# Software-pipelining the state-space scan: double-buffered state tile, in-place scan, lagged output matmuls, and a moved gains load

A Trainium2 kernel in raw Bass, reviewed for correctness before it was run.

## The reference

~~~python
import math
import jax, jax.numpy as jnp
from jax import lax
import numpy as np
D_MODEL = 2048
BATCH = 1
SEQ = 256
DEPTH = 1
N_MEM = 256
EPS = 1e-6
MIX_WIDTH = D_MODEL
ATTN_WIDTH = MIX_WIDTH // 2
SSM_WIDTH = MIX_WIDTH - ATTN_WIDTH
DIFF_HEADS = 8
DIFF_VDIM = ATTN_WIDTH // DIFF_HEADS
DIFF_QKDIM = DIFF_VDIM // 2
ROT_DIM = DIFF_QKDIM // 4
ROPE_THETA = 500000.0
Q_BLOCK = 128
IN_COLS = 3 * ATTN_WIDTH + SSM_WIDTH
SSM_GROUP = 16
SSM_GROUPS = SSM_WIDTH // SSM_GROUP
SSM_STATE = 64
DT_MIN = 0.001
DT_MAX = 0.1
XATTN_HEADS = 4
XATTN_HEAD_DIM = 128
XATTN_WIDTH = XATTN_HEADS * XATTN_HEAD_DIM
PEER_HEADS = 8
PEER_KEYS = 128
PEER_EXPERTS = PEER_KEYS * PEER_KEYS
PEER_QDIM = 256
PEER_TOPK = 16
PEER_CHUNK = 128
kernel_name = 'hymba_diffattn_s5_peer_block'
def rmsnorm(x, g):
    xf = x.astype(jnp.float32)
    y = xf * lax.rsqrt(jnp.mean(xf * xf, axis=-1, keepdims=True) + EPS)
    return (y * g.astype(jnp.float32)).astype(x.dtype)
def rope_tables(positions):
    freqs = ROPE_THETA ** (-jnp.arange(0, ROT_DIM, 2, dtype=jnp.float32) / ROT_DIM)
    ang = positions.astype(jnp.float32)[..., None] * freqs
    return jnp.cos(ang)[:, :, None, None, :], jnp.sin(ang)[:, :, None, None, :]
def partial_rope(t, cos, sin):
    half = ROT_DIM // 2
    r1, r2, rest = t[..., :half], t[..., half:ROT_DIM], t[..., ROT_DIM:]
    c, s = cos.astype(t.dtype), sin.astype(t.dtype)
    return jnp.concatenate([r1 * c - r2 * s, r1 * s + r2 * c, rest], axis=-1)
def diff_attention(q, k, v, lam):
    B, S, H, _, d = q.shape
    nblk = S // Q_BLOCK
    scale = DIFF_QKDIM ** -0.5
    qb = q.reshape(B, nblk, Q_BLOCK, H, 2, d).transpose(1, 0, 2, 3, 4, 5)
    k_idx = jnp.arange(S)
    def one_block(args):
        qblk, bi = args
        s = jnp.einsum('bqhcd,bkhcd->bhcqk', qblk, k).astype(jnp.float32) * scale
        q_idx = bi * Q_BLOCK + jnp.arange(Q_BLOCK)
        mask = k_idx[None, :] <= q_idx[:, None]
        p = jax.nn.softmax(jnp.where(mask, s, -jnp.inf), axis=-1)
        a = p[:, :, 0] - lam * p[:, :, 1]
        return jnp.einsum('bhqk,bkhe->bqhe', a.astype(v.dtype), v)
    out = lax.map(one_block, (qb, jnp.arange(nblk)))
    return out.transpose(1, 0, 2, 3, 4).reshape(B, S, H, v.shape[-1])
def s5_ssm(u, a_re, a_im, log_dt, b_re, b_im, c_re, c_im, d_skip):
    f32 = jnp.float32
    dt = jnp.exp(log_dt.astype(f32))[:, None]
    lre, lim = a_re.astype(f32), a_im.astype(f32)
    mag = jnp.exp(lre * dt)
    ang = lim * dt
    ab_re, ab_im = mag * jnp.cos(ang), mag * jnp.sin(ang)
    den = lre * lre + lim * lim
    f_re = ((ab_re - 1.0) * lre + ab_im * lim) / den
    f_im = (ab_im * lre - (ab_re - 1.0) * lim) / den
    br, bim = b_re.astype(f32), b_im.astype(f32)
    bb_re = f_re[..., None] * br - f_im[..., None] * bim
    bb_im = f_re[..., None] * bim + f_im[..., None] * br
    uf = u.astype(f32)
    bu_re = jnp.einsum('bsgh,gph->bsgp', uf, bb_re)
    bu_im = jnp.einsum('bsgh,gph->bsgp', uf, bb_im)
    S = u.shape[1]
    a_full_re = jnp.broadcast_to(ab_re, (1, S) + ab_re.shape)
    a_full_im = jnp.broadcast_to(ab_im, (1, S) + ab_im.shape)
    def combine(e1, e2):
        a1r, a1i, b1r, b1i = e1
        a2r, a2i, b2r, b2i = e2
        return (a2r * a1r - a2i * a1i,
                a2r * a1i + a2i * a1r,
                a2r * b1r - a2i * b1i + b2r,
                a2r * b1i + a2i * b1r + b2i)
    _, _, xr, xi = lax.associative_scan(combine, (a_full_re, a_full_im, bu_re, bu_im), axis=1)
    y = (jnp.einsum('bsgp,ghp->bsgh', xr, c_re.astype(f32))
         - jnp.einsum('bsgp,ghp->bsgh', xi, c_im.astype(f32))
         + d_skip.astype(f32) * uf)
    return y.astype(u.dtype)
def cross_attention(h, mem, wq, wkv, wo):
    B, S, _ = h.shape
    M = mem.shape[1]
    q = (h @ wq).reshape(B, S, XATTN_HEADS, XATTN_HEAD_DIM)
    kv = (mem @ wkv).reshape(M, B, 2, XATTN_HEADS, XATTN_HEAD_DIM) if False else (mem @ wkv).reshape(B, M, 2, XATTN_HEADS, XATTN_HEAD_DIM)
    k, v = kv[:, :, 0], kv[:, :, 1]
    s = jnp.einsum('bshd,bmhd->bhsm', q, k).astype(jnp.float32) * XATTN_HEAD_DIM ** -0.5
    p = jax.nn.softmax(s, axis=-1).astype(h.dtype)
    o = jnp.einsum('bhsm,bmhd->bshd', p, v).reshape(B, S, XATTN_WIDTH)
    return o @ wo
def peer(h, wq, sub_k1, sub_k2, u_tab, v_tab):
    B, S, D = h.shape
    half = PEER_QDIM // 2
    q = (h @ wq).reshape(B, S, PEER_HEADS, PEER_QDIM)
    s1 = jnp.einsum('bshd,hnd->bshn', q[..., :half], sub_k1).astype(jnp.float32)
    s2 = jnp.einsum('bshd,hnd->bshn', q[..., half:], sub_k2).astype(jnp.float32)
    t1, i1 = lax.top_k(s1, PEER_TOPK)
    t2, i2 = lax.top_k(s2, PEER_TOPK)
    cand = (t1[..., :, None] + t2[..., None, :]).reshape(B, S, PEER_HEADS, PEER_TOPK * PEER_TOPK)
    ts, ic = lax.top_k(cand, PEER_TOPK)
    e1 = jnp.take_along_axis(i1, ic // PEER_TOPK, axis=-1)
    e2 = jnp.take_along_axis(i2, ic % PEER_TOPK, axis=-1)
    experts = e1 * PEER_KEYS + e2
    gates = jax.nn.softmax(ts, axis=-1).astype(h.dtype)
    nc = (B * S) // PEER_CHUNK
    E = PEER_HEADS * PEER_TOPK
    hx = h.reshape(nc, PEER_CHUNK, D)
    ex = experts.reshape(nc, PEER_CHUNK, E)
    gt = gates.reshape(nc, PEER_CHUNK, E)
    def chunk(args):
        xc, ec, gc = args
        act = jnp.einsum('cd,ced->ce', xc, u_tab[ec])
        w = gc * jax.nn.gelu(act, approximate=False)
        return jnp.einsum('ce,ced->cd', w, v_tab[ec])
    return lax.map(chunk, (hx, ex, gt)).reshape(B, S, D)
def setup_inputs(seed: int = 0) -> dict:
    key = jax.random.key(seed)
    ks = iter(jax.random.split(key, 48))
    L, D, f32 = DEPTH, D_MODEL, jnp.float32
    def nrm(shape, scale):
        return jax.random.normal(next(ks), shape, f32) * scale
    def gain(shape):
        return 1.0 + 0.05 * jax.random.normal(next(ks), shape, f32)
    x = nrm((BATCH, SEQ, D), 1.0)
    mem = nrm((BATCH, N_MEM, D), 1.0)
    positions = (jax.random.randint(next(ks), (BATCH, 1), 0, 4096, dtype=jnp.int32)
                 + jnp.arange(SEQ, dtype=jnp.int32)[None, :])
    G, P, Hc = SSM_GROUPS, SSM_STATE, SSM_GROUP
    n = jnp.arange(P, dtype=f32)
    ssm_a_re = -0.5 * jnp.exp(0.02 * jax.random.normal(next(ks), (L, G, P), f32))
    ssm_a_im = math.pi * n + 0.02 * jax.random.normal(next(ks), (L, G, P), f32)
    ssm_log_dt = math.log(DT_MIN) + jax.random.uniform(next(ks), (L, G), f32) * (math.log(DT_MAX) - math.log(DT_MIN))
    return {
        'x': x,
        'mem': mem,
        'positions': positions,
        'mix_norm_g': gain((L, D)),
        'w_in': nrm((L, D, IN_COLS), D ** -0.5),
        'lam_q1': nrm((L, DIFF_QKDIM), 0.1),
        'lam_k1': nrm((L, DIFF_QKDIM), 0.1),
        'lam_q2': nrm((L, DIFF_QKDIM), 0.1),
        'lam_k2': nrm((L, DIFF_QKDIM), 0.1),
        'attn_head_g': gain((L, DIFF_VDIM)),
        'ssm_a_re': ssm_a_re,
        'ssm_a_im': ssm_a_im,
        'ssm_log_dt': ssm_log_dt,
        'ssm_b_re': nrm((L, G, P, Hc), (2 * Hc) ** -0.5),
        'ssm_b_im': nrm((L, G, P, Hc), (2 * Hc) ** -0.5),
        'ssm_c_re': nrm((L, G, Hc, P), (2 * P) ** -0.5),
        'ssm_c_im': nrm((L, G, Hc, P), (2 * P) ** -0.5),
        'ssm_d': nrm((L, G, Hc), 1.0),
        'glu_w': nrm((L, SSM_WIDTH, SSM_WIDTH), SSM_WIDTH ** -0.5),
        'glu_b': nrm((L, SSM_WIDTH), 0.01),
        'ssm_out_g': gain((L, SSM_WIDTH)),
        'w_out': nrm((L, MIX_WIDTH, D), MIX_WIDTH ** -0.5),
        'xattn_norm_g': gain((L, D)),
        'mem_norm_g': gain((L, D)),
        'xattn_wq': nrm((L, D, XATTN_WIDTH), D ** -0.5),
        'xattn_wkv': nrm((L, D, 2 * XATTN_WIDTH), D ** -0.5),
        'xattn_wo': nrm((L, XATTN_WIDTH, D), XATTN_WIDTH ** -0.5),
        'ffn_norm_g': gain((L, D)),
        'peer_wq': nrm((L, D, PEER_HEADS * PEER_QDIM), D ** -0.5),
        'peer_k1': nrm((L, PEER_HEADS, PEER_KEYS, PEER_QDIM // 2), (PEER_QDIM // 2) ** -0.5),
        'peer_k2': nrm((L, PEER_HEADS, PEER_KEYS, PEER_QDIM // 2), (PEER_QDIM // 2) ** -0.5),
        'peer_u': nrm((L, PEER_EXPERTS, D), D ** -0.5),
        'peer_v': nrm((L, PEER_EXPERTS, D), 0.5),
        'final_norm_g': gain((D,)),
    }
def reference(x, mem, positions, mix_norm_g, w_in, lam_q1, lam_k1, lam_q2, lam_k2,
              attn_head_g, ssm_a_re, ssm_a_im, ssm_log_dt, ssm_b_re, ssm_b_im,
              ssm_c_re, ssm_c_im, ssm_d, glu_w, glu_b, ssm_out_g, w_out,
              xattn_norm_g, mem_norm_g, xattn_wq, xattn_wkv, xattn_wo, ffn_norm_g,
              peer_wq, peer_k1, peer_k2, peer_u, peer_v, final_norm_g):
    B, S, D = x.shape
    cos, sin = rope_tables(positions)
    h = x
    for l in range(DEPTH):
        lam_init = 0.8 - 0.6 * math.exp(-0.3 * l)
        xn = rmsnorm(h, mix_norm_g[l])
        z = xn @ w_in[l]
        q = z[..., :ATTN_WIDTH].reshape(B, S, DIFF_HEADS, 2, DIFF_QKDIM)
        k = z[..., ATTN_WIDTH:2 * ATTN_WIDTH].reshape(B, S, DIFF_HEADS, 2, DIFF_QKDIM)
        v = z[..., 2 * ATTN_WIDTH:3 * ATTN_WIDTH].reshape(B, S, DIFF_HEADS, DIFF_VDIM)
        u = z[..., 3 * ATTN_WIDTH:].reshape(B, S, SSM_GROUPS, SSM_GROUP)
        q = partial_rope(q, cos, sin)
        k = partial_rope(k, cos, sin)
        lam = (jnp.exp(jnp.sum(lam_q1[l].astype(jnp.float32) * lam_k1[l].astype(jnp.float32)))
               - jnp.exp(jnp.sum(lam_q2[l].astype(jnp.float32) * lam_k2[l].astype(jnp.float32)))
               + lam_init)
        att = diff_attention(q, k, v, lam)
        att = (rmsnorm(att, attn_head_g[l]) * (1.0 - lam_init)).reshape(B, S, ATTN_WIDTH)
        y = s5_ssm(u, ssm_a_re[l], ssm_a_im[l], ssm_log_dt[l], ssm_b_re[l], ssm_b_im[l],
                   ssm_c_re[l], ssm_c_im[l], ssm_d[l]).reshape(B, S, SSM_WIDTH)
        g = jax.nn.gelu(y, approximate=False)
        g = g * jax.nn.sigmoid(g @ glu_w[l] + glu_b[l])
        ssm_out = rmsnorm(g, ssm_out_g[l])
        h = h + jnp.concatenate([att, ssm_out], axis=-1) @ w_out[l]
        hn = rmsnorm(h, xattn_norm_g[l])
        mn = rmsnorm(mem, mem_norm_g[l])
        h = h + cross_attention(hn, mn, xattn_wq[l], xattn_wkv[l], xattn_wo[l])
        h = h + peer(rmsnorm(h, ffn_norm_g[l]), peer_wq[l], peer_k1[l], peer_k2[l],
                     peer_u[l], peer_v[l])
    return rmsnorm(h, final_norm_g)
_drawn_inputs = setup_inputs
def setup_inputs(seed=0):
    import zlib
    import numpy as np
    out = dict(_drawn_inputs(seed))
    spreads = {}
    factors = {'lam_k1': 4.825,
     'lam_q2': 5.149,
     'ssm_a_re': 8.0,
     'glu_b': 5.98,
     'xattn_norm_g': 4.171,
     'mem_norm_g': 3.662}
    for name, (base, spread) in spreads.items():
        noise = np.random.default_rng([zlib.crc32(name.encode()), seed]).standard_normal(out[name].shape)
        drawn = base * np.exp(spread * noise) if base else spread * noise
        out[name] = __import__('jax').numpy.asarray(drawn.astype(out[name].dtype))
    for name, factor in factors.items():
        out[name] = (out[name] * factor).astype(out[name].dtype)
    return out
~~~

## The kernel before

This version passed the check below.

Parts that the change does not touch are left out, as marked.

~~~python
import math
from contextlib import ExitStack
import concourse.bass as bass
from concourse import mybir
F32 = mybir.dt.float32
F32R = mybir.dt.float32r
I32 = mybir.dt.int32
U32 = mybir.dt.uint32
BF16 = mybir.dt.bfloat16
ALU = mybir.AluOpType
ACT = mybir.ActivationFunctionType
AX = mybir.AxisListType
P = 128
D = 2048
S = 256
NT = S // P
DC = D // P
HEADS = 8
ATT = 1024
QK = 64
SSM_W = 1024
SSM_C = SSM_W // P
NBLK = 32
XH = 4
XW = 512
PH = 8
KEYS = 128
TOPK = 16
EPS = 1e-6
LAM_INIT = 0.8 - 0.6 * math.exp(-0.3 * 0)
TWO_PI = 2 * math.pi
PI_IN = 3.1415925
# ... lines 33 to 35 left out
ROUND = 1.5 * 2 ** 23
ROUND15 = 1.5 * 2 ** 8
NEG = -1e30
ROPE = [500000.0 ** (-j / 16.0) for j in range(0, 16, 2)]
# ... lines 40 to 48 left out
END = V0 + KEYS
UA = 32
POOL_UNITS = U0 + UA
PICKS_AT = [13, 26]
SLOTS = 4
CST = 18
QKV_ORDER = [0, 2, 1, 3, 4, 5]
STEPS = 4 * 24
ZERO_AT = 46
TABLES_AT = 10
BLOCK_EVERY = 3
BLOCKS_BEFORE = [-(-4 * n // BLOCK_EVERY) for n in range(25)]
HALF_AT = [STEPS // 3, 2 * STEPS // 3]
ROPE_AT, QKT_AT, S0_AT, S1_AT, MAX_AT, EXP_AT, COMB_AT, AT_AT = 1, 5, 11, 13, 18, 19, 23, 27
WO_ORDER = [0, 1, 4, 5, 2, 3, 6, 7] + list(range(8, 16))
assert BLOCKS_BEFORE[24] == NBLK
GELU_AT = [min(n for n in range(25) if BLOCKS_BEFORE[n] >= 4 * j + 4) + 2 for j in range(6)] + [23]
NAT_AT = {6: range(4), 9: range(4, 8)}
GROUPS = NBLK // 4
class Banks:
    def __init__(self):
        self.uses = [0] * 8
        self.at = {}
        self.unit = {}
    def add(self, name, bank, unit=None):
        self.at[name] = (bank, self.uses[bank])
        self.uses[bank] += 1
# ... lines 76 to 147 left out
def hymba_peer(nc, T):
    ctx = ExitStack()
    with ctx:
# ... lines 151 to 153 left out
        def sem(name):
            return ctx.enter_context(nc.semaphore(name))
# ... lines 156 to 160 left out
        H = at("H", 64, [P, NT, D])
# ... lines 162 to 173 left out
        maskd = sm("maskd", [P, 2, P])
        gains = sm("gains", [P, 4, DC])
        g_att = sm("g_att", [P, 1])
        g_att8 = sm("g_att8", [P, 1])
# ... lines 178 to 190 left out
        k = 84.25
        prm = at("prm", k, [P, 20, NBLK])
        k += 2.5
        st_max = at("st_max", k, [P, 32])
# ... lines 195 to 218 left out
        meml = at("meml", 136, [P, DC, S], F32R)
        XT2h = at("XT2h", 128, [P, DC, S], F32R)
        XT2l = at("XT2l", 144, [P, DC, S], F32R)
        att_n = at("att_n", 136, [P, NT, ATT])
        vnat = at("vnat", 144, [P, NT, ATT])
        junk = at("junk", 176, [P, D], BF16)
        hjunk = at("hjunk", 87.5, [P, P], BF16)
        BW = at("BW", 152, [P, 2, SSM_C, P])
        CW = at("CW", 160, [P, NBLK, 2, 32])
        yT = uT
        tab = [at(f"tab{i}", o, [P, 2, S]) for i, o in enumerate((176, 178, 190, 192))]
        tgrp = at("tgrp", 128, [P, 2, 2, 4, S])
        phF = at("phF", 168, [P, 2, 4, S])
        m1 = at("m1", 180, [P, 2, S])
        m2 = at("m2", 182, [P, 2, S])
        wmod = at("wmod", 184, [P, 2, S])
        sst = at("sst", 186, [P, 2, S])
        xst = at("xst", 188, [P, 2, S])
        phA = at("phA", 180, [P, 4, S])
        phR = at("phR", 184, [P, 4, S])
        kxT = at("kxT", 194, [P, XH, S])
        vx = at("vx", 198, [P, NT, XW])
        iota_t = at("iota_t", 202, [P, S])
        zero = at("zero", 203, [P, 512])
        diag = at("diag", 205, [P, NT, P])
        Rb = at("Rb", 206, [P, S])
        braw = at("braw", 180, [P, 2, SSM_C, 64])
        craw = at("craw", 184, [P, 2, NBLK, 16])
        ctmp = at("ctmp", 188, [P, 2, NBLK, 16])
        gTh = at("gTh", 152, [P, SSM_C, S], F32R)
        gTl = at("gTl", 160, [P, SSM_C, S], F32R)
        sqb = at("sqb", 176, [P, SSM_C, S])
        qxT = at("qxT", 88, [P, XH, S])
# ... lines 252 to 288 left out
        ps = [ctx.enter_context(nc.psum_tensor(f"ps{i}", [P, 512], F32)) for i in range(8)]
        ACTS = nc.dram_tensor("acts_dram", (KEYS, P, S), F32, kind="Internal").ap()
        TABD = nc.dram_tensor("tables_dram", (GROUPS, P, 2, 4, S), F32, kind="Internal").ap()
        GD = nc.dram_tensor("gates_dram", (KEYS * P * S, 1), F32, kind="Internal").ap()
# ... lines 293 to 297 left out
        s_small = sem("s_small")
        s_gain = sem("s_gain")
        s_bc = sem("s_bc")
        s_mem = sems("s_mem", 4)
# ... lines 302 to 316 left out
        s_hc = sem("s_hc")
        s_dve = sem("s_dve")
        s_act = sem("s_act")
        s_par = sem("s_par")
# ... lines 321 to 327 left out
        s_dg = sem("s_dg")
        s_dem = sem("s_dem")
        s_xs = sem("s_xs")
        s_ymm = sem("s_ymm")
        s_yv = sem("s_yv")
        s_ge = sem("s_ge")
# ... lines 334 to 363 left out
        def fill_done(eng, name):
            b, _ = plan.at[name]
            if name in plan.unit:
                eng.wait_ge(s_used, plan.unit[name] + 1)
            else:
                eng.wait_ge(full[b], plan.fills[name])
            return ps[b]
        def stored(eng, name):
            b, n = plan.at[name]
            eng.wait_ge(taken[b], n + 1)
        def took(ins, name):
            return ins.then_inc(taken[plan.at[name][0]], 1)
        block = ctx.enter_context(nc.Block())
        @block.sync
        def _(sp):
            for x in range(4):
                part = slice(512 * x, 512 * x + 512)
                sp.dma_start(mem[:, :, part], T["mem"][:, :, part]).then_inc(s_mem[x], 16)
            def load(src, k):
                sp.dma_start(raw[k][:, :], src).then_inc(s_raw[k], 16)
            def tables(j):
                return 0 if j < 0 else NBLK if j == 23 else min(NBLK, BLOCKS_BEFORE[max(0, j - 3)] + 2)
            def segment(name, first, n):
                for j in range(n):
                    u = first + j
                    if u >= SLOTS:
                        sp.wait_ge(s_used, u - SLOTS + 1)
                    load(T[name][j], u % SLOTS)
                    if u == WO0 + 1:
                        for x in range(2):
                            for i in range(3):
# ... lines 395 to 405 left out
                    if name == "w_qkv":
                        for b in range(tables(j - 1), tables(j)):
                            sp.wait_ge(s_tst[b // 4 % 2], 16 * (b // 8 + 1))
                            if b >= 4:
                                sp.wait_ge(s_dem, b - 3)
                            sp.dma_start(tab[b % 4][:, :, :], TABD[b // 4, :, :, b % 4]).then_inc(s_tab[b % 4], 16)
            segment("w_mk", 0, 4)
            segment("w_mv", 4, 4)
# ... lines 414 to 433 left out
            for g in range(2):
                sp.wait_ge(s_store[g], 16 * (KEYS // 8))
            sp.dma_start(g_fin[:, :], T["g_fin"].to_broadcast([P, D])).then_inc(s_gf, 16)
            with sp.Fori(0, KEYS // 8 - 1) as i:
                for g in range(2):
# ... lines 439 to 452 left out
        def _(pool):
            G = nc.gpsimd
# ... lines 455 to 462 left out
            G.iota(iota_t[:, :], [[1, S]], base=0, channel_multiplier=0,
                   allow_small_or_imprecise_dtypes=True).then_inc(s_cst, 1)
            for j in range(8):
                G.memset(freq[:, j:j + 1], ROPE[j]).then_inc(s_cst, 1)
# ... lines 467 to 471 left out
            with pool.Fori(0, POOL_UNITS // SLOTS) as i:
                for j in range(SLOTS):
                    pool.wait_ge(s_hi, i * SLOTS + (j + 1))
                    G.tensor_tensor(lo[j][:, :], raw[j][:, :], hi[j][:, :].bitcast(F32),
                                    ALU.subtract).then_inc(s_lo_pool, 1)
            pool.wait_ge(s_idx, NT)
            pool.wait_ge(s_gz, 16 * 64)
# ... lines 479 to 483 left out
                        G.indirect_dma_start(GD, bass.IndirectOffsetOnAxis(ap=eidx[:, t, h, r:r + 1], axis=0),
                                             gate[:, t, h, r:r + 1], None,
                                             compute_op=ALU.add).then_inc(s_scat, 16)
        @block.scalar
        def _(act):
            A = nc.scalar
            own = Chain(act, s_act)
            smalls = [
                (g_att[:, :], T["g_att"]), (g_ssm[:, :], T["g_ssm"]),
                (glu_b[:, :], T["glu_b"]), (d_skip[:, :], T["d_skip"]),
                (lamv[:, :, :], T["lam"].unsqueeze(0).to_broadcast([P, 4, QK])),
                (posi[:, :], T["pos"]), (prm[:, 0, :], T["a_re"]), (prm[:, 1, :], T["a_im"]),
                (prm[0:64, 2, :], T["log_dt"][0:1, :].to_broadcast([64, NBLK])),
                (prm[64:128, 2, :], T["log_dt"][1:2, :].to_broadcast([64, NBLK])),
            ]
            act.dma_start(gains[:, :, :], T["gains"]).then_inc(s_gain, 16)
            for dst, src in smalls:
                act.dma_start(dst, src).then_inc(s_small, 16)
            act.dma_start(braw[:, :, :, :], T["bT"]).then_inc(s_bc, 16)
            act.dma_start(craw[:, :, :, :], T["cT"]).then_inc(s_bc, 16)
            def gelu(j):
                act.wait_ge(s_yv, j + 1)
                A.activation(yT[:, j], yT[:, j], ACT.Gelu).then_inc(s_ge, 1)
            def split(u):
                act.wait_ge(s_raw[u % SLOTS], 16 * (u // SLOTS + 1))
                A.activation(hi[u % SLOTS][:, :], raw[u % SLOTS][:, :], ACT.Copy).then_inc(s_hi, 1)
            def norm_stats(kk, X):
                for t in range(NT):
                    if t or kk:
                        act.wait_ge(s_sq, NT * kk + t)
                    A.activation(junk[:, :], X[:, t], ACT.Square,
# ... lines 515 to 519 left out
            def norm_hi(kk, g, cps=range(8)):
                dst = (memh, XTh, XT2h, XT2h, XTh)[kk]
                for cp in cps:
                    b = fill_done(act, ("norm", kk, cp))
                    for c in range(2):
                        A.activation(dst[:, 2 * cp + c], b[:, 256 * c:256 * c + 256], ACT.Copy,
                                     scale=gains[:, g, 2 * cp + c:2 * cp + c + 1]).then_inc(s_hc, 1)
            def evac(name, dst, cols=slice(0, 256), scale=1.0, by=1):
                src = fill_done(act, name)[:, cols]
                if by > 1:
                    src = src.rearrange("p (x t) -> p x t", x=by)
                took(A.activation(dst, src, ACT.Copy, scale=scale), name)
            def table_group(g):
                act.wait_ge(s_phase, g + 1)
                if g == 0:
                    act.wait_ge(s_used, 8)
                if g > 1:
                    act.wait_ge(s_tst[g % 2], 16 * (g // 2))
                cos, sin, ph = tgrp[:, g % 2, 0], tgrp[:, g % 2, 1], phF[:, g % 2]
                A.activation(sin, ph, ACT.Sin, scale=2 * PI_IN).then_inc(s_sin, 1)
                A.activation(cos, ph, ACT.Abs).then_inc(s_sin, 1)
                act.wait_ge(s_sin, 2 * g + 2)
                own(A.activation(cos, cos, ACT.Sin, scale=-2 * PI_IN, bias=quarter[:, 0:1]))
                own.settle()
                act.dma_start(TABD[g], tgrp[:, g % 2]).then_inc(s_tst[g % 2], 16)
            act.wait_ge(s_cst, CST)
            act.wait_ge(s_gain, 16)
            norm_hi(0, 0, range(4))
            split(0)
# ... lines 549 to 560 left out
            act.wait_ge(s_small, 16 * len(smalls))
            own(A.activation(prm[:, 3, :], prm[:, 2, :], ACT.Exp))
            split(4)
            act.wait_ge(s_par, 1)
            own(A.activation(prm[:, 6, :], prm[:, 4, :], ACT.Exp))
            A.activation(lams[:, 2:4], lams[:, 0:2], ACT.Exp).then_inc(s_parv, 1)
            split(5)
            act.wait_ge(s_par, 2)
            own(A.activation(prm[:, 8, :], prm[:, 7, :], ACT.Sin))
            own(A.activation(prm[:, 9, :], prm[:, 7, :], ACT.Sin, scale=0.5))
            own(A.activation(rsin[:, :, :], rcos[:, :, :], ACT.Sin))
            own(A.activation(rcos[:, :, :], rcos[:, :, :], ACT.Sin, scale=0.5))
# ... lines 573 to 575 left out
            own.settle()
            A.activation(prm[:, 9, :], prm[:, 9, :], ACT.Identity, scale=-1.0, bias=one[:, 0:1]).then_inc(s_parv, 1)
            A.activation(rcos[:, :, :], rcos[:, :, :], ACT.Identity, scale=-1.0, bias=one[:, 0:1]).then_inc(s_parv, 1)
            def weights(u):
# ... lines 580 to 756 left out
        def _(dve):
            V = nc.vector
# ... lines 759 to 773 left out
            def ssm_weights():
# ... lines 775 to 818 left out
                for g in range(2):
                    r = slice(64 * g, 64 * g + 64)
                    V.tensor_tensor(CW[r, :, 1, 16 * g:16 * g + 16], ctmp[r, 0], ctmp[r, 1],
                                    ALU.subtract).then_inc(s_bw, 1)
            def norm_rstd(kk):
                o = 4 * (kk % 2)
# ... lines 825 to 840 left out
            def norm_lo(kk, g, hc0, cps=range(8)):
                dh, dl = ((memh, meml), (XTh, XTl), (XT2h, XT2l), (XT2h, XT2l), (XTh, XTl))[kk]
                for cp in cps:
                    dve.wait_ge(s_hc, hc0 + 2 * cp + 2)
                    for c in range(2):
                        ins = V.scalar_tensor_tensor(dl[:, 2 * cp + c], fill_done(dve, ("norm", kk, cp))[:, 256 * c:256 * c + 256],
                                                     gains[:, g, 2 * cp + c:2 * cp + c + 1],
                                                     dh[:, 2 * cp + c].bitcast(F32), ALU.mult, ALU.subtract)
                        if c == 0:
                            own(ins)
                        else:
                            took(ins, ("norm", kk, cp))
            def phases(g):
                if g == 0:
# ... lines 855 to 858 left out
                for x, b in blocks:
                    own(V.tensor_scalar(phR[:, x], iota_t[:, :], prm[:, 10, b:b + 1], ROUND, ALU.mult, ALU.add))
                for x, b in blocks:
                    own(V.tensor_scalar(phA[:, x], iota_t[:, :], prm[:, 11, b:b + 1], None, ALU.mult))
                own.settle()
                for x, b in blocks:
                    own(V.scalar_tensor_tensor(phR[:, x], phR[:, x], ROUND, phA[:, x], ALU.subtract, ALU.subtract))
                own.settle()
                for x, b in blocks:
                    own(V.scalar_tensor_tensor(phF[:, g % 2, x], iota_t[:, :], prm[:, 12, b:b + 1], phR[:, x],
                                               ALU.mult, ALU.subtract))
                own.settle()
                V.tensor_scalar(phF[:, g % 2], phF[:, g % 2], 0.5, -0.5, ALU.min, ALU.max).then_inc(s_phase, 1)
# ... lines 872 to 898 left out
            dve.wait_ge(s_parv, 1)
            own(V.tensor_tensor(lams[:, 4:5], lams[:, 3:4], lams[:, 2:3], ALU.subtract))
            V.tensor_scalar(g_att8[:, :], g_att[:, :], 1.0 - LAM_INIT, None, ALU.mult).then_inc(s_par, 1)
            own.settle()
            own(V.tensor_scalar(lams[:, 5:6], lams[:, 4:5], -LAM_INIT, None, ALU.add))
            own(V.tensor_scalar(pr(10), pr(7), 1.0 / TWO_PI, None, ALU.mult))
            own.settle()
            own(V.tensor_scalar(pr(11), pr(10), ROUND15, None, ALU.add))
            own.settle()
            own(V.tensor_scalar(pr(11), pr(11), -ROUND15, None, ALU.add))
            own.settle()
            V.tensor_tensor(pr(12), pr(10), pr(11), ALU.subtract).then_inc(s_par, 1)
            norm_spread(1)
            ssm_weights()
            phases(0)
            for j in range(8):
                if j < 7:
                    phases(1 + j)
                evac(("uw", j), uT[:, j])
            def scan_block(b):
                bank = fill_done(dve, ("bu", b))[:, :].rearrange("p (c t) -> p c t", c=2)
                dve.wait_ge(s_tab[b % 4], 16 * (b // 4 + 1))
                if b:
                    dve.wait_ge(s_xs, 2 * b)
                cos = tab[b % 4][:, 0:1].to_broadcast([P, 2, S])
                sin = tab[b % 4][:, 1:2].to_broadcast([P, 2, S])
                own(V.tensor_tensor(m1[:, :, :], bank, cos, ALU.mult))
                took(V.tensor_tensor(m2[:, :, :], bank, sin, ALU.mult), ("bu", b))
                own.settle()
                stored(dve, ("bu", b))
                own(V.tensor_tensor(wmod[:, 0], m1[:, 0], m2[:, 1], ALU.add))
                own(V.tensor_tensor(wmod[:, 1], m1[:, 1], m2[:, 0], ALU.subtract))
                own.settle()
                r = prm[:, 6, b:b + 1].to_broadcast([P, S])
                for c in range(2):
                    own(V.tensor_tensor_scan(sst[:, c], r, wmod[:, c], 0.0, ALU.mult, ALU.add))
                own.settle()
                own(V.tensor_tensor(m1[:, :, :], sst[:, :, :], cos, ALU.mult))
                V.tensor_tensor(m2[:, :, :], sst[:, :, :], sin, ALU.mult).then_inc(s_dem, 1)
                own.settle()
                dve.wait_ge(s_dem, b + 1)
                if b >= 1:
                    dve.wait_ge(s_ymm, b)
                V.tensor_tensor(xst[:, 0], m1[:, 0], m2[:, 1], ALU.subtract).then_inc(s_xs, 1)
                V.tensor_tensor(xst[:, 1], m1[:, 1], m2[:, 0], ALU.add).then_inc(s_xs, 1)
            def y_out(j):
                dve.wait_ge(s_ymm, 4 * j + 4)
                V.scalar_tensor_tensor(yT[:, j], uT[:, j], d_skip[:, j:j + 1], ps[6 + j % 2][:, 0:256],
                                       ALU.mult, ALU.add).then_inc(s_yv, 1)
            def slot(s):
                scan_block(s)
                if s % 4 == 2 and s >= 6:
                    y_out(s // 4 - 1)
            def rope(hf, t):
                z = zqk[:, t].rearrange("p (h d) -> p h d", d=QK)
                r1, r2 = z[:, :, 0:8], z[:, :, 8:16]
                c = rcos[:, t:t + 1].to_broadcast([P, 16, 8])
                s = rsin[:, t:t + 1].to_broadcast([P, 16, 8])
                a = m1[:, :, :].rearrange("p a (b h d) -> p (a b) h d", b=2, d=8)
                if t or hf:
                    dve.wait_ge(s_rope, 2 * (2 * hf + t))
                own(V.tensor_tensor(a[:, 0], r1, c, ALU.mult))
                own(V.tensor_tensor(a[:, 1], r2, s, ALU.mult))
                own(V.tensor_tensor(a[:, 2], r1, s, ALU.mult))
                own(V.tensor_tensor(a[:, 3], r2, c, ALU.mult))
                own.settle()
                V.tensor_tensor(r1, a[:, 0], a[:, 1], ALU.subtract).then_inc(s_rope, 1)
                V.tensor_tensor(r2, a[:, 2], a[:, 3], ALU.add).then_inc(s_rope, 1)
            def combine(hf, k):
                p, o = (p0, p1)[k], 16 * hf + 8 * k
                dve.wait_ge(s_exp, o + 8)
                own(V.reciprocal(st_rec[:, o:o + 8], st_sum[:, o:o + 8]))
                own.settle()
                own(V.tensor_scalar(st_rec[:, o + 1:o + 8:2], st_rec[:, o + 1:o + 8:2], lams[:, 5:6], None, ALU.mult))
                own.settle()
                for h in range(4):
                    own(V.tensor_scalar(p[:, 2 * h + 1], p[:, 2 * h + 1], st_rec[:, o + 2 * h + 1:o + 2 * h + 2],
                                        None, ALU.mult))
                own.settle()
                for h in range(4):
                    V.scalar_tensor_tensor(p[:, 2 * h], p[:, 2 * h], st_rec[:, o + 2 * h:o + 2 * h + 1],
                                           p[:, 2 * h + 1], ALU.mult, ALU.add).then_inc(s_comb, 1)
            def attention_step(g, hf):
                x = g - HALF_AT[hf]
                if x == ROPE_AT:
                    dve.wait_ge(s_xs, 2 * -(-g // BLOCK_EVERY))
                    for t in range(NT):
                        for kq in range(2):
                            stored(dve, ("qkv", 2 * hf + kq, t))
                        rope(hf, t)
                    dve.wait_ge(s_rope, 4 * hf + 4)
                if 0 <= x - S0_AT - 1 < 2:
                    i = x - S0_AT - 1
                    if hf and i == 0:
                        for j in range(3):
                            fill_done(dve, ("aT", 0, j))
                    b = fill_done(dve, ("s0", hf, i))
                    took(V.scalar_tensor_tensor(p0[:, i:i + 7:2], b[:, :].rearrange("p (c n) -> p c n", c=4), QK ** -0.5,
                                                maskd[:, 1:2].to_broadcast([P, 4, P]), ALU.mult, ALU.add), ("s0", hf, i))
                if 0 <= x - S1_AT - 1 < 4:
                    i = x - S1_AT - 1
                    b = fill_done(dve, ("s1", hf, i))
                    o = 4 * (i // 2) + i % 2
                    took(V.scalar_tensor_tensor(p1[:, o:o + 3:2], b[:, :].rearrange("p (c n) -> p c n", c=2), QK ** -0.5,
                                                maskd[:, :, :].rearrange("p a n -> p (a n)").unsqueeze(1).to_broadcast([P, 2, S]),
                                                ALU.mult, ALU.add), ("s1", hf, i))
                if x == MAX_AT:
                    for i in range(2, 4):
                        stored(dve, ("s1", hf, i))
                    o = 16 * hf
                    own(V.tensor_reduce(st_max[:, o:o + 8], p0[:, :, :], AX.X, ALU.max))
                    own(V.tensor_reduce(st_max[:, o + 8:o + 16], p1[:, :, :], AX.X, ALU.max))
                    own.settle()
                    for k in range(2):
                        V.tensor_scalar(st_max[:, o + 8 * k:o + 8 * k + 8], st_max[:, o + 8 * k:o + 8 * k + 8], -1.0,
                                        None, ALU.mult).then_inc(s_smax, 1)
                if x in (COMB_AT, COMB_AT + 1):
                    combine(hf, x - COMB_AT)
            for g in range(STEPS):
                for hf in range(2):
                    attention_step(g, hf)
                if g % BLOCK_EVERY == 0:
                    slot(g // BLOCK_EVERY)
            y_out(7)
            for j in range(SSM_C):
                dve.wait_ge(s_gl, j + 1)
                V.tensor_tensor(gTl[:, j], yT[:, j], gTh[:, j].bitcast(F32), ALU.subtract).then_inc(s_bw, 1)
            dve.wait_ge(s_hsq, 16)
            V.tensor_scalar(head_ms[:, :], head_ms[:, :], 1.0 / P, EPS, ALU.mult, ALU.add).then_inc(s_hms, 1)
            dve.wait_ge(s_hrt, 1)
            own(V.reciprocal(head_ms[:, :], head_ms[:, :]))
            own.settle()
            for i in range(4):
                t, hf = i // 2, i % 2
                b = fill_done(dve, ("av", i))
                took(V.tensor_tensor(att_n[:, t, 512 * hf:512 * hf + 512].rearrange("p (h e) -> p h e", h=4),
                                     b[:, :].rearrange("p (h e) -> p h e", h=4),
                                     head_ms[:, 4 * i:4 * i + 4].unsqueeze(2).to_broadcast([P, 4, P]), ALU.mult), ("av", i))
            def gated(j):
                stored(dve, ("glu", j))
# ... lines 1039 to 1041 left out
            for i in range(4):
                dve.wait_ge(s_hc, 32 + i + 1)
                b = fill_done(dve, ("oT", i))
                took(V.scalar_tensor_tensor(mixl[:, 2 * i:2 * i + 2], b[:, :].rearrange("p (h t) -> p h t", h=2),
                                            g_att8[:, 0:1], mixh[:, 2 * i:2 * i + 2].bitcast(F32),
                                            ALU.mult, ALU.subtract), ("oT", i))
            for j in range(6, SSM_C):
                gated(j)
# ... lines 1050 to 1055 left out
            for j in range(SSM_C):
                dve.wait_ge(s_hc, 36 + j + 1)
                V.tensor_tensor(mixl[:, SSM_C + j], yT[:, j], mixh[:, SSM_C + j].bitcast(F32),
                                ALU.subtract).then_inc(s_mixs, 1)
            def residual(name, cb, t):
                b = fill_done(dve, (name, cb, t))
                took(V.tensor_tensor(H[:, t, 512 * cb:512 * cb + 512], b[:, :], H[:, t, 512 * cb:512 * cb + 512],
                                     ALU.add), (name, cb, t))
            dve.wait_ge(s_x, 32)
# ... lines 1065 to 1172 left out
            def rest(i, j, base_hi, per):
                dve.wait_ge(s_hi, i * per + (base_hi + j + 1))
                V.tensor_tensor(lo[j % SLOTS][:, :], raw[j % SLOTS][:, :], hi[j % SLOTS][:, :].bitcast(F32),
                                ALU.subtract).then_inc(s_lo_vec, 1)
            with dve.Fori(0, (KEYS - UA) // 4) as i:
                for j in range(4):
                    rest(i, j, POOL_UNITS, 4)
            with dve.Fori(0, KEYS // 8) as i:
                for g in range(2):
# ... lines 1182 to 1187 left out
                    dve.wait_ge(s_w, i * 4 + (2 * g + 1))
                    V.tensor_tensor(Wl[:, g], Wf[:, :, :], Wh[:, g].bitcast(F32), ALU.subtract).then_inc(s_w, 1)
                    for j in range(4):
                        rest(i, 4 * g + j, V0, 8)
# ... lines 1192 to 1210 left out
        def _(pe):
            M = nc.tensor
            def bank(name):
                b, n = plan.at[name]
                if n:
# ... lines 1216 to 1235 left out
            def spread(kk):
                b = bank(("rb", kk))
                pe.wait_ge(s_dg, NT * (kk + 1))
                filled(M.matmul(b[:, 0:256], ones[:, :], diag[:, :, :].rearrange("p t n -> p (t n)"),
                                start=True, stop=True), ("rb", kk))
            def cols_unit(name, u, xh=XTh, xl=XTl, ready=None):
                b = bank(name)
                unit(u)
                s = u % SLOTS
# ... lines 1245 to 1249 left out
                ins.then_inc(s_used, 1)
            def rows_unit(name, u, q, n, xh, xl, step=None, ready=False):
                if q == 0:
                    b = [bank((*name, t)) for t in range(NT)]
                else:
                    b = [ps[plan.at[(*name, t)][0]] for t in range(NT)]
                unit(u)
                s = u % SLOTS
                for c in range(4):
                    if ready:
                        stored(pe, ("xo", c))
                    for t in range(NT):
                        k = 4 * q + c
                        x_h, x_l = xh[:, k, P * t:P * t + P], xl[:, k, P * t:P * t + P]
                        w_h, w_l = hi[s][:, 512 * c:512 * c + 512], lo[s][:, 512 * c:512 * c + 512]
                        M.matmul(b[t][:, :], x_h, w_h, start=k == 0, stop=False)
                        M.matmul(b[t][:, :], x_h, w_l, start=False, stop=False)
                        ins = M.matmul(b[t][:, :], x_l, w_h, start=False, stop=k == 4 * n - 1)
                    if c == 3:
                        used(ins)
# ... lines 1270 to 1290 left out
            pe.wait_ge(s_bw, 2)
            def bu(b):
                if b >= NBLK:
                    return
                j, q = b // 4, b % 4
                r = slice(32 * q, 32 * q + 32)
                out = bank(("bu", b))
                if q == 0:
                    stored(pe, ("uw", j))
                for c in range(2):
                    ins = M.matmul(out[:, 256 * c:256 * c + 256], BW[r, c, j], uT[r, j], start=True, stop=True,
                                   skip_group_check=True)
                filled(ins, ("bu", b))
            def y(b):
                if b < 0:
                    return
                j, q = b // 4, b % 4
                if q == 0 and j >= 2:
                    pe.wait_ge(s_yv, j - 1)
                pe.wait_ge(s_xs, 2 * b + 2)
                out = ps[6 + j % 2][32 * q:32 * q + 32, 0:256]
                M.matmul(out, CW[:, b, 0], xst[:, 0], start=True, stop=False, skip_group_check=True)
                M.matmul(out, CW[:, b, 1], xst[:, 1], start=False, stop=True,
                         skip_group_check=True).then_inc(s_ymm, 1)
            def slot(s):
                bu(s)
                y(s - 1)
            def glu(j):
                unit(GLU0 + j)
                s = (GLU0 + j) % SLOTS
                for c in range(2):
                    b = bank(("glu", 2 * j + c))
                    for kk in range(SSM_C):
                        o = 1024 * c + P * kk
                        ins = three(b[:, 0:256], hi[s][:, o:o + P], lo[s][:, o:o + P], gTh[:, kk], gTl[:, kk],
                                    kk == 0, kk == SSM_C - 1)
                used(ins)
            def attention_step(g, hf):
                x = g - HALF_AT[hf]
                if 0 <= x - QKT_AT < 4:
                    i = x - QKT_AT
                    kq, t = i // 2, i % 2
                    b = bank(("qkT", hf, i))
                    pe.wait_ge(s_rope, 4 * hf + 4)
                    for h in range(4):
# ... lines 1336 to 1338 left out
                if 0 <= x - S0_AT < 2:
                    i = x - S0_AT
                    b = bank(("s0", hf, i))
                    if i == 0:
                        for k in range(4):
                            stored(pe, ("qkT", hf, k))
                    r = slice(64 * i, 64 * i + 64)
                    for h in range(4):
                        ins = M.matmul(b[:, P * h:P * h + P], qkT[r, 0, h, 0:P], qkT[r, 1, h, 0:P], start=True, stop=True,
                                       skip_group_check=True)
                    filled(ins, ("s0", hf, i))
                if 0 <= x - S1_AT < 4:
                    i = x - S1_AT
                    b = bank(("s1", hf, i))
                    c = i % 2
                    r = slice(64 * c, 64 * c + 64)
                    for k in range(2):
                        h = 2 * (i // 2) + k
                        ins = M.matmul(b[:, S * k:S * k + S], qkT[r, 0, h, P:S], qkT[r, 1, h, 0:S], start=True, stop=True,
                                       skip_group_check=True)
                    filled(ins, ("s1", hf, i))
                if x == AT_AT:
                    b = bank(("aT", hf, 0))
                    pe.wait_ge(s_comb, 8 * hf + 4)
                    for h in range(4):
                        ins = M.transpose(b[:, P * h:P * h + P], p0[:, 2 * h], ident[:, :])
                    filled(ins, ("aT", hf, 0))
                if 1 <= x - AT_AT < 3:
                    i = x - AT_AT
                    b = bank(("aT", hf, i))
                    pe.wait_ge(s_comb, 8 * hf + 4 + 2 * i)
                    for k in range(2):
                        for kk in range(2):
                            ins = M.transpose(b[:, P * (2 * k + kk):P * (2 * k + kk) + P],
                                              p1[:, 2 * (2 * (i - 1) + k), P * kk:P * kk + P], ident[:, :])
                    filled(ins, ("aT", hf, i))
            for cb in range(6):
                def step(x, cb=cb):
                    g = 16 * cb + x
                    if g % BLOCK_EVERY == 0:
                        slot(g // BLOCK_EVERY)
                    for hf in range(2):
                        attention_step(g, hf)
                rows_block(("qkv", cb), QKV0 + 4 * cb, 4, XTh, XTl, step)
            y(NBLK - 1)
            for hf in range(2):
                for i in range(3):
                    stored(pe, ("aT", hf, i))
                for t in range(NT):
                    stored(pe, ("qkv", 4 + hf, t))
            for i in range(4):
                t, hf = i // 2, i % 2
                b = bank(("av", i))
                for x in range(4):
                    h = 4 * hf + x
                    out = b[:, P * x:P * x + P]
                    if t == 0:
                        ins = M.matmul(out, aT0[:, h], vnat[:, 0, P * h:P * h + P], start=True, stop=True,
                                       skip_group_check=True)
                    else:
                        for kk in range(2):
                            ins = M.matmul(out, aT1[:, h, kk], vnat[:, kk, P * h:P * h + P],
                                           start=kk == 0, stop=kk == 1, skip_group_check=True)
                filled(ins, ("av", i))
            pe.wait_ge(s_bw, 2 + SSM_C)
            for j in range(3):
                glu(j)
            for i in range(4):
                b = bank(("oT", i))
                for t in range(NT):
                    stored(pe, ("av", 2 * t + i // 2))
# ... lines 1410 to 1416 left out
            for n in range(16):
# ... lines 1418 to 1421 left out
                if n == 0:
                    b = bank(("ssq", 0))
                    for j in range(SSM_C):
                        pe.wait_ge(s_mixs, j + 1)
# ... lines 1426 to 1439 left out
            def scores(h):
                b = bank(("xs", h))
                stored(pe, ("xq", h))
                for t in range(NT):
                    ins = M.matmul(b[:, S * t:S * t + S], qxT[:, h, P * t:P * t + P], kxT[:, h], start=True,
                                   stop=True, skip_group_check=True)
                filled(ins, ("xs", h))
            def probs(h):
                b = bank(("xp", h))
                pe.wait_ge(s_xpn, 2 * h + 2)
                for kk in range(2):
# ... lines 1451 to 1538 left out
def kernel(**inputs):
# ... lines 1540 to 1580 left out
    T = {n[3:]: nc.dram_tensor(n, v.shape, mybir.dt.from_np(v.dtype), kind="ExternalInput").ap()
# ... lines 1582 to 1584 left out
    T["out"] = nc.dram_tensor("out", (S, D), F32, kind="ExternalOutput").ap()
# ... lines 1586 to 1589 left out
~~~

## The change

The scan for each state block is split into three stages, `turn_back`, `scan` and `states`, so that the Vector engine starts rotating block s before it finishes the rotation back of block s-1. The scan runs in place in `m1`, which frees room for a separate `dem` buffer and a double-buffered `xst`. The TensorEngine's output matmuls lag one slot further (`y(s - 2)`). The `gains` load becomes the first DMA on the sync queue, so the first normalisation can begin sooner.

~~~diff
--- before.py
+++ after.py
@@ -230,11 +230,10 @@
         tgrp = at("tgrp", 128, [P, 2, 2, 4, S])
         phF = at("phF", 168, [P, 2, 4, S])
         m1 = at("m1", 180, [P, 2, S])
         m2 = at("m2", 182, [P, 2, S])
-        wmod = at("wmod", 184, [P, 2, S])
-        sst = at("sst", 186, [P, 2, S])
-        xst = at("xst", 188, [P, 2, S])
+        dem = at("dem", 184, [P, 2, S])
+        xst = at("xst", 186, [P, 2, 2, S])
         phA = at("phA", 180, [P, 4, S])
         phR = at("phR", 184, [P, 4, S])
         kxT = at("kxT", 194, [P, XH, S])
         vx = at("vx", 198, [P, NT, XW])
@@ -375,8 +374,9 @@
             return ins.then_inc(taken[plan.at[name][0]], 1)
         block = ctx.enter_context(nc.Block())
         @block.sync
         def _(sp):
+            sp.dma_start(gains[:, :, :], T["gains"]).then_inc(s_gain, 16)
             for x in range(4):
                 part = slice(512 * x, 512 * x + 512)
                 sp.dma_start(mem[:, :, part], T["mem"][:, :, part]).then_inc(s_mem[x], 16)
             def load(src, k):
@@ -495,9 +495,8 @@
                 (posi[:, :], T["pos"]), (prm[:, 0, :], T["a_re"]), (prm[:, 1, :], T["a_im"]),
                 (prm[0:64, 2, :], T["log_dt"][0:1, :].to_broadcast([64, NBLK])),
                 (prm[64:128, 2, :], T["log_dt"][1:2, :].to_broadcast([64, NBLK])),
             ]
-            act.dma_start(gains[:, :, :], T["gains"]).then_inc(s_gain, 16)
             for dst, src in smalls:
                 act.dma_start(dst, src).then_inc(s_small, 16)
             act.dma_start(braw[:, :, :, :], T["bT"]).then_inc(s_bc, 16)
             act.dma_start(craw[:, :, :, :], T["cT"]).then_inc(s_bc, 16)
@@ -914,40 +913,50 @@
             for j in range(8):
                 if j < 7:
                     phases(1 + j)
                 evac(("uw", j), uT[:, j])
-            def scan_block(b):
+            def turn_back(b):
                 bank = fill_done(dve, ("bu", b))[:, :].rearrange("p (c t) -> p c t", c=2)
                 dve.wait_ge(s_tab[b % 4], 16 * (b // 4 + 1))
+                if b:
+                    dve.wait_ge(s_dem, b)
+                cos = tab[b % 4][:, 0:1].to_broadcast([P, 2, S])
+                sin = tab[b % 4][:, 1:2].to_broadcast([P, 2, S])
+                own(V.tensor_tensor(m1[:, :, :], bank, cos, ALU.mult))
+                took(V.tensor_tensor(m2[:, :, :], bank, sin, ALU.mult), ("bu", b))
+            def scan(b):
+                own.settle()
+                stored(dve, ("bu", b))
+                re_in = own(V.tensor_tensor(m1[:, 0], m1[:, 0], m2[:, 1], ALU.add))
+                im_in = own(V.tensor_tensor(m1[:, 1], m1[:, 1], m2[:, 0], ALU.subtract))
+                r = prm[:, 6, b:b + 1].to_broadcast([P, S])
+                for c, n in ((0, re_in), (1, im_in)):
+                    dve.wait_ge(s_dve, n)
+                    own(V.tensor_tensor_scan(m1[:, c], r, m1[:, c], 0.0, ALU.mult, ALU.add))
+                own.settle()
+                if b >= 2:
+                    dve.wait_ge(s_ymm, b - 1)
                 if b:
                     dve.wait_ge(s_xs, 2 * b)
                 cos = tab[b % 4][:, 0:1].to_broadcast([P, 2, S])
                 sin = tab[b % 4][:, 1:2].to_broadcast([P, 2, S])
-                own(V.tensor_tensor(m1[:, :, :], bank, cos, ALU.mult))
-                took(V.tensor_tensor(m2[:, :, :], bank, sin, ALU.mult), ("bu", b))
-                own.settle()
-                stored(dve, ("bu", b))
-                own(V.tensor_tensor(wmod[:, 0], m1[:, 0], m2[:, 1], ALU.add))
-                own(V.tensor_tensor(wmod[:, 1], m1[:, 1], m2[:, 0], ALU.subtract))
-                own.settle()
-                r = prm[:, 6, b:b + 1].to_broadcast([P, S])
-                for c in range(2):
-                    own(V.tensor_tensor_scan(sst[:, c], r, wmod[:, c], 0.0, ALU.mult, ALU.add))
-                own.settle()
-                own(V.tensor_tensor(m1[:, :, :], sst[:, :, :], cos, ALU.mult))
-                V.tensor_tensor(m2[:, :, :], sst[:, :, :], sin, ALU.mult).then_inc(s_dem, 1)
+                own(V.tensor_tensor(xst[:, b % 2], m1[:, :, :], cos, ALU.mult))
+                V.tensor_tensor(dem[:, :, :], m1[:, :, :], sin, ALU.mult).then_inc(s_dem, 1)
+            def states(b):
+                x = xst[:, b % 2]
                 own.settle()
                 dve.wait_ge(s_dem, b + 1)
-                if b >= 1:
-                    dve.wait_ge(s_ymm, b)
-                V.tensor_tensor(xst[:, 0], m1[:, 0], m2[:, 1], ALU.subtract).then_inc(s_xs, 1)
-                V.tensor_tensor(xst[:, 1], m1[:, 1], m2[:, 0], ALU.add).then_inc(s_xs, 1)
+                V.tensor_tensor(x[:, 0], x[:, 0], dem[:, 1], ALU.subtract).then_inc(s_xs, 1)
+                V.tensor_tensor(x[:, 1], x[:, 1], dem[:, 0], ALU.add).then_inc(s_xs, 1)
             def y_out(j):
                 dve.wait_ge(s_ymm, 4 * j + 4)
                 V.scalar_tensor_tensor(yT[:, j], uT[:, j], d_skip[:, j:j + 1], ps[6 + j % 2][:, 0:256],
                                        ALU.mult, ALU.add).then_inc(s_yv, 1)
             def slot(s):
-                scan_block(s)
+                turn_back(s)
+                if s:
+                    states(s - 1)
+                scan(s)
                 if s % 4 == 2 and s >= 6:
                     y_out(s // 4 - 1)
             def rope(hf, t):
                 z = zqk[:, t].rearrange("p (h d) -> p h d", d=QK)
@@ -980,9 +989,9 @@
                                            p[:, 2 * h + 1], ALU.mult, ALU.add).then_inc(s_comb, 1)
             def attention_step(g, hf):
                 x = g - HALF_AT[hf]
                 if x == ROPE_AT:
-                    dve.wait_ge(s_xs, 2 * -(-g // BLOCK_EVERY))
+                    dve.wait_ge(s_dem, -(-g // BLOCK_EVERY))
                     for t in range(NT):
                         for kq in range(2):
                             stored(dve, ("qkv", 2 * hf + kq, t))
                         rope(hf, t)
@@ -1018,8 +1027,9 @@
                 for hf in range(2):
                     attention_step(g, hf)
                 if g % BLOCK_EVERY == 0:
                     slot(g // BLOCK_EVERY)
+            states(NBLK - 1)
             y_out(7)
             for j in range(SSM_C):
                 dve.wait_ge(s_gl, j + 1)
                 V.tensor_tensor(gTl[:, j], yT[:, j], gTh[:, j].bitcast(F32), ALU.subtract).then_inc(s_bw, 1)
@@ -1308,14 +1318,14 @@
                 if q == 0 and j >= 2:
                     pe.wait_ge(s_yv, j - 1)
                 pe.wait_ge(s_xs, 2 * b + 2)
                 out = ps[6 + j % 2][32 * q:32 * q + 32, 0:256]
-                M.matmul(out, CW[:, b, 0], xst[:, 0], start=True, stop=False, skip_group_check=True)
-                M.matmul(out, CW[:, b, 1], xst[:, 1], start=False, stop=True,
+                M.matmul(out, CW[:, b, 0], xst[:, b % 2, 0], start=True, stop=False, skip_group_check=True)
+                M.matmul(out, CW[:, b, 1], xst[:, b % 2, 1], start=False, stop=True,
                          skip_group_check=True).then_inc(s_ymm, 1)
             def slot(s):
                 bu(s)
-                y(s - 1)
+                y(s - 2)
             def glu(j):
                 unit(GLU0 + j)
                 s = (GLU0 + j) % SLOTS
                 for c in range(2):
@@ -1379,8 +1389,9 @@
                         slot(g // BLOCK_EVERY)
                     for hf in range(2):
                         attention_step(g, hf)
                 rows_block(("qkv", cb), QKV0 + 4 * cb, 4, XTh, XTl, step)
+            y(NBLK - 2)
             y(NBLK - 1)
             for hf in range(2):
                 for i in range(3):
                     stored(pe, ("aT", hf, i))
~~~

## The check

The check is the build for the chip, then a run in the instruction-level simulator with its race detector on. The run must end, and the outputs must be finite and agree with the reference within bounds. The ways it can end:

A. it passes
B. a data race: two accesses to the same memory (SBUF, PSUM or DRAM) that nothing orders, a PSUM bank conflict among them
C. a semaphore race: a wait that different increments can meet, or an increment or clear that is not ordered with a wait and can change what the wait sees
D. deadlock or hang: instructions wait on each other for ever, whether the build finds the cycle, the simulator stops, or the run times out
E. NaN or inf turns up in an output or on the way
F. wrong values: finite, but they differ from the reference by more than the check allows
G. a read of memory that was never written or still holds another tile's data, or an access out of bounds
H. the build refuses the kernel: no space, an operand or instruction that the hardware rules do not allow, or a check of the builder such as low-precision accumulation
I. the chip stops the program with an error

## The review, before the run

**Space.** `m1` takes 180–182 KiB, `m2` 182–184, `dem` 184–186 and `xst` 186–190 (2·2·256·4 bytes = 4 KiB). `tab[2]` starts at 190. The old five buffers covered the same 180–190. `phA`/`phR` overlap this range, but their last readers are settled inside `phases`. `ctmp` (188–192) overlaps `xst[:, 1]`, which is now first written one slot later than the old `xst` was.

**`m1`, `m2`.** `turn_back(b)` overwrites both. The last readers of `m1` are the two multiplies of `scan(b-1)`, and the second increments `s_dem`. `dve.wait_ge(s_dem, b)` therefore covers both, because one engine completes in order. The kernel already relied on this: the bank of `bu` is released by the second multiply only. The readers of `m2` were waited for by count before the scans.

**In-place scan.** `re_in` reads `m1[:, 0]` and `m2[:, 1]`; `im_in` reads `m1[:, 1]` and `m2[:, 0]`. Neither touches the other's output. Each scan waits for its own producer's count, and its input and output coincide exactly, element by element. This needs `own(...)` to return its running count; `Chain` is not shown.

**`dem`.** It is written in `scan(b)` after `dve.wait_ge(s_xs, 2 * b)`, so both subtract/add steps of block b-1 have finished. `states(b)` reads it after `dve.wait_ge(s_dem, b + 1)`, with `own.settle()` covering the cosine half in `xst`.

**`xst`.** `scan(b)` reuses half b%2 after `wait_ge(s_ymm, b - 1)`, which means y(0..b-2) are done. `y(b)` waits for `s_xs >= 2 * b + 2`, both increments of `states(b)`. In `states`, `x[:, 0]` uses `dem[:, 1]` and `x[:, 1]` uses `dem[:, 0]`, so in-place order does not matter. The rotation signs match the old code.

**Deadlock, PE against DVE.** PE slot s issues `bu(s)`, then `y(s-2)`, which needs `states(s-2)` from DVE slot s-1. DVE slot s needs `bu(s)` and `y(s-2)`. No edge points forward. After the loop PE issues y(30) and y(31). They need `s_xs` of 62 (slot 31) and 64 (the trailing `states(NBLK - 1)`). `y_out(7)` needs `s_ymm` 32 and gets it.

**`y_out` and PSUM.** `y_out(j)` runs in slot s = 4j+6 and needs `s_ymm` s-2; `scan(s)` has already waited for s-1. `y(4j)` waits for `s_yv >= j-1`, given in DVE slot 4j-2, and now runs in PE slot 4j+2. Banks 6 and 7 are never rewritten before they are read.

**Tables.** `s_dem` of block b depends on `y(b-2)`. SP, at unit j, waits for at most block BLOCKS_BEFORE[j-3]-3. That lies at PE step at most 4j-19, in unit j-5 or earlier, already loaded. At j = 23 it waits for block 27, step 81, unit 20. No cycle arises. Both table reads come no later than the `s_dem` increment, so the reload of `tab[b % 4]` is safe.

**ACT.** `gelu(j)` still depends on PE reaching slot 4j+6, exactly as before.

**Rope scratch.** Rope writes `m1` at g = 33 and 65, waiting for `s_dem` 11 and 22. Slots 0–10 and 0–21 precede those steps in DVE order, so the waits are reachable and exact. The following `turn_back` comes after `wait_ge(s_rope, 4 * hf + 4)`.

**Gains.** There is one DMA and one increment of 16. ACT still waits for `s_gain`, and DVE's use follows through `s_hc`. The count for `smalls` is unchanged.

**Numerics.** The same fp32 products and sums are taken in the same order. Every `xst` half is fully written before it is read.

**Least trust.** The return value of `own` deserves it, since `dve.wait_ge(s_dve, n)` cannot be built from anything but a number. The explicit use as a count, with `Chain` left unedited, suggests it already returns one. Next comes any hidden later tenant of 184–190 KiB, though one on 188–190 already had to wait for y(31) reading the old `xst`.

Chances: A 89%, B 4%, C 1%, D 2%, E 0.5%, F 1%, G 0.5%, H 2%, I 0%.

Forecast: A

## The result

The version passed the check.

## Which parts matter

Each of these was run through the same check:

- the change without its part at lines 379 to 499 (from `for x in range(4):`) of the kernel before: passed the check
- the change without its part at lines 1022 to 1313 (from `y_out(7)`) of the kernel before: was refused by the build ("AssertionError: matmul output free dimension mismatch: expected 512 (rhs free dimension), but got 256 /   line 1280, in rows_unit: step(4 * q + c) /   line 1388, in step: slot(g // BLOCK_EVERY)")

## Why

**Reuse of `m1` and `m2`.** `turn_back(b)` overwrites both after `dve.wait_ge(s_dem, b)`. Count b of `s_dem` comes from the second multiply of `scan(b-1)`. The cosine multiply, which also reads `m1`, stands just before it on the same engine. The race detector accepted this order.

**The in-place scan.** The add reads `m1[:, 0]` and `m2[:, 1]`; the subtract reads `m1[:, 1]` and `m2[:, 0]`. Neither result lands on an input of the other. Each scan waits for the count of its own producer, through `dve.wait_ge(s_dve, n)`. Had the two lines crossed the halves of `m1`, the second could have read a result in place of an operand. Not run.

**`dem` has one copy.** `states(b-1)` reads it, and `scan(b)` rewrites it after `dve.wait_ge(s_xs, 2 * b)`. Blocks 0 to b-1 give exactly 2b increments.

**`xst` has two halves.** `scan(b)` writes half b%2, last read by `y(b-2)`. The blocks `y(0)` to `y(b-2)` give b-1 increments, the value in `dve.wait_ge(s_ymm, b - 1)`. A wait one lower would let the multiply overwrite a half that the TensorEngine may still be reading. Not run.

**Rope's wait.** Rope borrows `m1` at g = 33 and g = 65. By g = 33, slots 0 to 10 have been issued, so `s_dem` reaches 11, which is what `dve.wait_ge(s_dem, -(-g // BLOCK_EVERY))` asks. `states(10)` is issued only in slot 11, later in the same Vector stream, so `s_xs` can reach only 20 there. The old wait on `s_xs` asked for 22. Kept, it would have made the Vector engine wait for its own later instruction. Not run.

**The ends of the pipeline.** Slot 31 of the TensorEngine issues `y(29)`, and the two calls after the loop issue `y(30)` and `y(31)`. Slot 31 of the Vector engine brings `s_xs` to 62, and `states(NBLK - 1)` brings it to the 64 that `y(31)` needs. `y_out(7)` then needs `s_ymm` 32, and 32 blocks give it. Without `y(NBLK - 2)` the count would stop at 31. Without the trailing `states` call, `y(31)` would never start. Neither was run alone.

**What the partial runs show.** The version without the part at lines 379 to 499 passed. The range fits the move of the `gains` load, so the verdict does not depend on that move.

The version without the part at lines 1022 to 1313 was refused: "matmul output free dimension mismatch: expected 512 (rhs free dimension), but got 256". With the four-dimensional `xst`, the old operand `xst[:, 0]` names both complex parts of one half, 2·256 columns. The matmuls must therefore pick the half and the part, as in `xst[:, b % 2, 0]`. The range starts at `y_out(7)`, so the trailing `states` call very likely belongs to it. The build stopped before that call could matter.

**What stays unsettled.** `Chain` is left out above, so that `own` returns its running count is inferred from its use and from the pass. No run removed a single wait, so none shows which waits are strictly needed.

## On a chip

The simulator pass leaves open how `tensor_tensor_scan` behaves on silicon when its output is exactly its input; nothing shown measures that. The reuse of `m1` after `s_dem` also relies on the earlier cosine multiply having finished when the later multiply signals. The Trainium skill's page "PSUM — Partial Sum Buffer" calls the VectorE queue strict FIFO, which supports this, but no chip run is shown.

## The review in hindsight

The forecast of A was right. What decided it was counting each semaphore to the end of the pipeline: `s_xs` of 62 and then 64 against the waits of `y(30)` and `y(31)`, `s_ymm` 32 for `y_out(7)`, and `s_dem` 11 and 22 at the two rope steps. The second deciding step was checking that the in-place add and subtract touch different halves of `m1`.

There are two small gaps. The review showed that the new rope wait is reachable but did not say why the old one had to go: with `states` lagging one slot, `s_xs` stops at 20 at the first rope step, where 22 was asked. It also did not check the shape of the matmul operand against the new rank of `xst`; the build refused the old indexing in one of the partial runs.

The doubt about `own` was placed fairly, since its class is not printed. The argument from its use as a number was an inference, and the pass agrees with it.

## What to carry to other kernels

When a step is split and its second half moves one trip later, recount every wait on the semaphore that half increments, above all the waits that stand between the two halves on the same engine. Then count the drain after the loop: a call made on every trip that lags by n trips needs n trailing calls, and the last waits must meet the full totals. When a buffer gains a dimension for double buffering, re-index every reader and every writer; here the build refused a matmul that still used the old index.
